# A change to a kernel

A Trainium2 kernel in Tile. Each change is traced through the code before it is run; then its result is given, and at the end why.

## The inputs

From the reference program:

~~~python
D_MODEL = 1024
BATCH = 1
SEQ = 512
DEPTH = 1
HEAD_DIM = 64
NSA_HEADS = 8
NSA_KV_HEADS = 2
SWA_HEADS = 8
SWA_KV_HEADS = 2
N_HEADS = NSA_HEADS + SWA_HEADS
MIX_WIDTH = N_HEADS * HEAD_DIM
CMP_LEN = 32
CMP_STRIDE = 16
CMP_HIDDEN = 128
SEL_LEN = 64
N_SEL = 16
NSA_WINDOW = 512
NSA_Q_BLOCK = 64
SWA_WINDOW = 128
SWA_Q_BLOCK = 128
D_FF = 2816
CONV_W = 3
PLE_DIM = 256
RMS_EPS = 1e-6
NEG_INF = -1e30
FORCE_BONUS = 1e6
NSA_Q_W = NSA_HEADS * HEAD_DIM
NSA_KV_W = NSA_KV_HEADS * HEAD_DIM
NSA_GATE_W = 3 * NSA_HEADS
SWA_Q_W = SWA_HEADS * HEAD_DIM
SWA_KV_W = SWA_KV_HEADS * HEAD_DIM
IN_SPLITS = [NSA_Q_W] + [NSA_KV_W] * 6 + [NSA_GATE_W, SWA_Q_W, SWA_KV_W, SWA_KV_W]
IN_WIDTH = sum(IN_SPLITS)
IN_SPLIT_POINTS = [int(v) for v in np.cumsum(IN_SPLITS)[:-1]]
kernel_name = 'hybrid_nsa_swa_sink_convffn_block'
_drawn_inputs = setup_inputs
def setup_inputs(seed: int = 0) -> dict:
    key = jax.random.key(seed)
    ks = jax.random.split(key, 24)
    f32 = jnp.float32
    L = DEPTH
    def nrm(k, shape, scale):
        return jax.random.normal(k, shape, f32) * scale
    def gain(k):
        return 1.0 + 0.02 * jax.random.normal(k, (L, D_MODEL), f32)
    return {
        'x': nrm(ks[0], (BATCH, SEQ, D_MODEL), 1.0),
        'p': nrm(ks[1], (DEPTH, BATCH, SEQ, PLE_DIM), 1.0),
        'attn_pre_g': gain(ks[2]),
        'w_in': nrm(ks[3], (L, D_MODEL, IN_WIDTH), D_MODEL ** -0.5),
        'cmp_pe_k': nrm(ks[4], (L, CMP_LEN, HEAD_DIM), 0.02),
        'cmp_w1_k': nrm(ks[5], (L, CMP_LEN * HEAD_DIM, CMP_HIDDEN), (CMP_LEN * HEAD_DIM) ** -0.5),
        'cmp_w2_k': nrm(ks[6], (L, CMP_HIDDEN, HEAD_DIM), CMP_HIDDEN ** -0.5),
        'cmp_pe_v': nrm(ks[7], (L, CMP_LEN, HEAD_DIM), 0.02),
        'cmp_w1_v': nrm(ks[8], (L, CMP_LEN * HEAD_DIM, CMP_HIDDEN), (CMP_LEN * HEAD_DIM) ** -0.5),
        'cmp_w2_v': nrm(ks[9], (L, CMP_HIDDEN, HEAD_DIM), CMP_HIDDEN ** -0.5),
        'sinks': nrm(ks[10], (L, SWA_HEADS), 1.0),
        'w_o': nrm(ks[11], (L, MIX_WIDTH, D_MODEL), MIX_WIDTH ** -0.5),
        'attn_post_g': gain(ks[12]),
        'mlp_pre_g': gain(ks[13]),
        'w_gate_up': nrm(ks[14], (L, D_MODEL, 2 * D_FF), D_MODEL ** -0.5),
        'conv_w': nrm(ks[15], (L, CONV_W, D_FF), CONV_W ** -0.5),
        'conv_b': nrm(ks[16], (L, D_FF), 0.01),
        'w_down': nrm(ks[17], (L, D_FF, D_MODEL), D_FF ** -0.5),
        'mlp_post_g': gain(ks[18]),
        'w_ple': nrm(ks[19], (L, PLE_DIM, D_MODEL), PLE_DIM ** -0.5),
        'w_ple_gate': nrm(ks[20], (L, D_MODEL, D_MODEL), D_MODEL ** -0.5),
    }
def setup_inputs(seed=0):
    import zlib
    import numpy as np
    out = dict(_drawn_inputs(seed))
    spreads = {}
    factors = {'cmp_pe_k': 8.0,
     'cmp_pe_v': 6.058,
     'attn_post_g': 3.629,
     'mlp_pre_g': 3.42,
     'conv_b': 23.411,
     'mlp_post_g': 18.652}
    for name, (base, spread) in spreads.items():
        noise = np.random.default_rng([zlib.crc32(name.encode()), seed]).standard_normal(out[name].shape)
        drawn = base * np.exp(spread * noise) if base else spread * noise
        out[name] = __import__('jax').numpy.asarray(drawn.astype(out[name].dtype))
    for name, factor in factors.items():
        out[name] = (out[name] * factor).astype(out[name].dtype)
    return out
~~~

## The kernel

This version passes the check below.

~~~python
from contextlib import contextmanager
import numpy as np
import concourse.bass as bass
import concourse.tile as tile
from concourse import mybir
F32 = mybir.dt.float32
F32R = mybir.dt.float32r
I32 = mybir.dt.int32
AF = mybir.ActivationFunctionType
ALU = mybir.AluOpType
P = 128
T = 512
D = 1024
KC = D // P
NFF = 22
NQT = T // P
HD = 64
NCMP = 32
EPS = 1e-6
BIG = 1e34
SLOPES = [float(np.float32(2.0 ** (-(h + 1) / 2.0))) for h in range(16)]
C_GPRE, C_GPOST, C_GMLP, C_GMPOST = 0, 8, 16, 24
C_CW = 32
C_CB = C_CW + 3 * NFF
C_SINK = C_CB + NFF
C_PEK = C_SINK + 8
C_PEV = C_PEK + 16
NCOL = C_PEV + 16
URGENT = -100000
FILL = 100000
LATE = 200000
SLOTS = {"u": 23, "kn": 4, "p": 6, "pt": 3, "tt": 2}
YTAG = ["u"] * 11 + ["p"] * 6 + ["kn"] * 3 + ["pt"] * 2
TCARGS = dict(schedule_with_timeline_sim=True)
FILL_STEP = 650.0
RATES = [0.5, 0.5, 0.7, 0.7]
class Block:
    def __init__(self, tc, io, ctx):
        self.tc = tc
        self.nc = tc.nc
        self.io = io
        en = ctx.enter_context
        self.cp = en(tc.tile_pool(name="const", bufs=1))
        self.up = en(tc.tile_pool(name="u", bufs=1))
        self.wrp = en(tc.tile_pool(name="wr", bufs=2))
        self.whp = en(tc.tile_pool(name="wh", bufs=3))
        self.rp = en(tc.tile_pool(name="rb", bufs=2))
        self.sp = en(tc.tile_pool(name="s", bufs=4))
        self.tp = en(tc.tile_pool(name="tiny", bufs=2))
        self.pp = en(tc.tile_pool(name="ps", bufs=1, space=bass.MemoryType.PSUM))
        self.n = 0
        self.phase = "x"
        self.mark = {}
        self.fillers = []
        self.credit = 0.0
        self.rate = 1.0
        self.last = None
        self.pinned = None
    @contextmanager
    def prio(self, base):
        tc = self.tc
        keep = tc.cur_priority
        tc.cur_priority = max(base, self.mark.get(base, base))
        yield
        self.mark[base] = tc.cur_priority
        tc.cur_priority = keep
    def nm(self, s):
        self.n += 1
        return f"{self.phase}_{s}_{self.n}"
    def u(self, shape, dtype=F32, tag="u"):
        return self.up.tile(shape, dtype, tag=tag, name=self.nm("u"), bufs=SLOTS[tag])
    def s(self, shape, dtype=F32, tag="s"):
        return self.sp.tile(shape, dtype, tag=tag, name=self.nm("s"), bufs={"s": 4, "as": 2}[tag])
    def tiny(self, shape, tag, dtype=F32, bufs=2):
        return self.tp.tile(shape, dtype, tag=tag, name=self.nm(tag), bufs=bufs)
    def ps(self, tag):
        bufs = {"mm": 2, "s": 3, "t": 2, "o": 1}[tag]
        return self.pp.tile([P, T], F32, tag=tag, name=self.nm("ps" + tag), bufs=bufs)
    ROT = ["mm", "s", "t", "mm", "s", "t", "s", "o"]
    def weight(self, src, n=1024, hi="act", lo="dve"):
        nc = self.nc
        raw = self.wrp.tile([P, n], F32, tag="wr", name=self.nm("wr"))
        nc.sync.dma_start(raw, src)
        wt = self.whp.tile([P, 2, n], F32R, tag="wh", name=self.nm("wh"))
        if hi == "act":
            nc.scalar.activation(wt[:, 0, :], raw, AF.Copy)
        elif hi == "dve":
            nc.vector.tensor_copy(wt[:, 0, :], raw)
        else:
            nc.gpsimd.tensor_scalar(wt[:, 0, :], raw, 1.0, 1.0, op0=ALU.mult, op1=ALU.mult)
        eng = nc.vector if lo == "dve" else nc.gpsimd
        eng.tensor_sub(wt[:, 1, :], raw, wt[:, 0, :].bitcast(F32))
        return wt
    def mm3(self, ps, wt, off, x, start, stop):
        mm = self.nc.tensor.matmul
        hi = wt[:, 0, off : off + P]
        lo = wt[:, 1, off : off + P]
        self.pin(mm(ps, hi, x[:, 0, :], start=start, stop=False))
        mm(ps, hi, x[:, 1, :], start=False, stop=False)
        mm(ps, lo, x[:, 0, :], start=False, stop=stop)
    def pin(self, r):
        if self.pinned is not None:
            self.tc.add_manual_dep(r.ins, self.pinned.name, mybir.DependencyInfo(
                mybir.DependencyClass.NoSync, mybir.DependencyReason.DATA), reason="filler")
    def gemm_steps(self, ps, wt, xs, start=True, stop=True):
        n = len(xs)
        for i, x in enumerate(xs):
            self.mm3(ps, wt, i * P, x, start and i == 0, stop and i == n - 1)
            yield
    def gemm(self, *a, **k):
        for _ in self.gemm_steps(*a, **k):
            pass
    def fill(self, ns):
        self.credit += ns * self.rate
        while self.credit > 0 and self.fillers:
            self.credit -= FILL_STEP
            self.fill_step()
    def fill_step(self):
        phase, self.phase = self.phase, "fill"
        self.pinned = self.last
        try:
            next(self.fillers[0])
        except StopIteration:
            self.fillers.pop(0)
        self.pinned = None
        self.phase = phase
    def drain(self, gen):
        while any(f is gen for f in self.fillers):
            self.fill_step()
    def att(self, r):
        self.last = r.ins
        return r
    def rstd(self, acc, cname):
        with self.prio(URGENT):
            return self.rstd_(acc, cname)
    def rstd_(self, acc, cname):
        nc = self.nc
        ps = self.ps("t")
        for tb in range(NQT):
            nc.tensor.matmul(ps[:, tb : tb + 1], acc[:, tb * P : (tb + 1) * P], self.ones, start=True, stop=True)
        v = self.tiny([P, NQT], "rv")
        nc.vector.tensor_scalar(v, ps[:, 0:NQT], 1.0 / D, EPS, op0=ALU.mult, op1=ALU.add)
        sh = self.tiny([P, NQT], "rsh", I32)
        nc.vector.tensor_scalar(sh, v.bitcast(I32), 1, None, op0=ALU.logical_shift_right)
        y = self.cp.tile([P, NQT], F32, name=cname + "c")
        nc.vector.tensor_scalar(y.bitcast(I32), sh, -1.0, float(0x5F3759DF), op0=ALU.mult, op1=ALU.add)
        t = self.tiny([P, NQT], "rt")
        h = self.tiny([P, NQT], "rh")
        nc.vector.tensor_scalar(h, v, -0.5, None, op0=ALU.mult)
        for _ in range(3):
            nc.vector.tensor_mul(t, y, y)
            nc.vector.tensor_mul(t, t, h)
            nc.vector.scalar_tensor_tensor(y, t, 1.5, y, op0=ALU.add, op1=ALU.mult)
        pb = self.ps("t")
        for tb in range(NQT):
            nc.tensor.transpose(pb[:, tb * P : (tb + 1) * P], y[:, tb : tb + 1].broadcast_to([P, P]), self.ident)
        rb = self.rp.tile([P, T], F32, tag="rb", name=cname + "b")
        nc.vector.tensor_copy(rb, pb)
        return y, rb
    def square_acc(self, acc, src, first):
        nc = self.nc
        if first:
            nc.scalar.activation(acc, src, AF.Square)
        else:
            sq = self.s([P, T])
            nc.scalar.activation(sq, src, AF.Square)
            nc.vector.tensor_add(acc, acc, sq)
    def load_late(self, dst, src):
        self.tc.keep_in_program_order(self.nc.sync.dma_start(dst, src))
    def move(self, dst, src):
        self.nc.sync.dma_start(dst.bitcast(F32), src.bitcast(F32))
    def consts(self):
        nc, cp = self.nc, self.cp
        self.cols = cp.tile([P, NCOL], F32, name="cols")
        nc.scalar.dma_start(self.cols, self.io["cols"])
        self.ones = cp.tile([P, 1], F32, name="ones")
        nc.gpsimd.memset(self.ones, 1.0)
        self.ident = cp.tile([P, P], F32, name="ident")
        nc.gpsimd.memset(self.ident, 1.0)
        nc.gpsimd.affine_select(out=self.ident, in_=self.ident, compare_op=ALU.is_equal, fill=0.0, base=0,
                                pattern=[[-1, P]], channel_multiplier=1)
    def col(self, i):
        return self.cols[:, i : i + 1]
    def bias_tables(self):
        self.phase = "biastables"
        nc = self.nc
        fr = nc.gpsimd.to_reg(BIG)
        it = self.s([P, T], I32)
        nc.gpsimd.iota(it, pattern=[[-1, T]], base=T - P, channel_multiplier=1)
        dist = self.u([P, 7 * P])
        self.dist = dist[:, :T]
        nc.vector.tensor_copy(self.dist, it)
        nc.gpsimd.affine_select(out=self.dist, in_=self.dist, compare_op=ALU.is_ge, fill=fr, base=T - P,
                                pattern=[[-1, T]], channel_multiplier=1)
        self.dist_w = dist[:, T : 6 * P]
        nc.gpsimd.affine_select(out=self.dist_w, in_=self.dist[:, T - 2 * P :], compare_op=ALU.is_ge, fill=fr, base=-1,
                                pattern=[[1, 2 * P]], channel_multiplier=-1)
        ic = self.s([P, NQT, NCMP], I32)
        nc.gpsimd.iota(ic, pattern=[[P, NQT], [-16, NCMP]], base=-31, channel_multiplier=1)
        self.dist_c = dist[:, 6 * P :].rearrange("p (t n) -> p t n", n=NCMP)
        nc.vector.tensor_copy(self.dist_c, ic)
        nc.gpsimd.affine_select(out=self.dist_c, in_=self.dist_c, compare_op=ALU.is_ge, fill=fr, base=-31,
                                pattern=[[P, NQT], [-16, NCMP]], channel_multiplier=1)
        self.rowok = self.cp.tile([P, 1], F32, name="rowok")
        nc.gpsimd.affine_select(out=self.rowok, in_=self.ones, compare_op=ALU.is_ge, fill=0.0, base=-31,
                                pattern=[[0, 1]], channel_multiplier=1)
        self.nsink = self.cp.tile([P, 8], F32, name="nsink")
        nc.vector.tensor_scalar(self.nsink, self.cols[:, C_SINK : C_SINK + 8], -1.0, None, op0=ALU.mult)
        self.qscale = self.cp.tile([P, 8], F32, name="qscale")
        for h in range(16):
            sl = SLOPES[8 + h if h < 8 else h - 8]
            nc.gpsimd.memset(self.qscale[h % 2 * 64 : h % 2 * 64 + 64, h // 2 : h // 2 + 1], -(HD ** -0.5) / sl)
    def load_x(self):
        self.phase = "loadx"
        nc = self.nc
        self.xg = []
        self.wv = []
        acc = self.s([P, T])
        for c in range(KC):
            if c % 2 == 0:
                x2 = self.u([P, 2, T], F32, "p")
            xt = x2[:, c % 2, :]
            nc.sync.dma_start(xt, self.io["xT"][:, c, :])
            self.wv.append(self.weight(self.io["wv"][c], 408))
            g = self.u([P, 2, T], F32R)
            nc.scalar.activation(g[:, 0, :], xt, AF.Copy, scale=self.col(C_GPRE + c))
            nc.vector.scalar_tensor_tensor(g[:, 1, :], xt, self.col(C_GPRE + c), g[:, 0, :].bitcast(F32),
                                           op0=ALU.mult, op1=ALU.subtract)
            self.square_acc(acc, xt, c == 0)
            self.xg.append(g)
        self.xacc = acc
    def v_natural(self):
        self.phase = "vnatural"
        nc = self.nc
        NV = 408
        pv = [self.ps(t) for t in ("s", "s", "s", "o")]
        for c in range(KC):
            x = self.xg[c]
            hi, lo = self.wv[c][:, 0, :], self.wv[c][:, 1, :]
            for tb in range(NQT):
                ts = slice(tb * P, (tb + 1) * P)
                o = pv[tb][:, :NV]
                nc.tensor.matmul(o, x[:, 0, ts], hi, start=c == 0, stop=False)
                nc.tensor.matmul(o, x[:, 0, ts], lo, start=False, stop=False)
                nc.tensor.matmul(o, x[:, 1, ts], hi, start=False, stop=c == KC - 1)
        self.r1c, self.r1b = self.rstd(self.xacc, "r1")
        self.vs = []
        self.gate = self.cp.tile([P, NQT, 24], F32, name="gate")
        for tb in range(NQT):
            v = self.s([P, T])
            nc.scalar.activation(v[:, :NV], pv[tb][:, :NV], AF.Copy, scale=self.r1c[:, tb : tb + 1])
            vt = self.u([P, 6, 2, HD], F32R)
            vv = v[:, : 6 * HD].rearrange("p (k d) -> p k d", k=6)
            nc.vector.tensor_copy(vt[:, :, 0, :], vv)
            nc.vector.tensor_sub(vt[:, :, 1, :], vv, vt[:, :, 0, :].bitcast(F32))
            self.vs.append(vt)
            e = self.tiny([P, 24], "ge")
            nc.scalar.activation(e, v[:, 6 * HD : NV], AF.Exp, scale=-1.0)
            nc.vector.tensor_scalar(e, e, 1.0, None, op0=ALU.add)
            nc.vector.reciprocal(self.gate[:, tb, :], e)
    def proj_weight(self, f, lo="dve"):
        return self.weight(self.io["win"][f], lo=lo)
    def proj(self, wt, f=None):
        nc = self.nc
        ps = self.ps("mm")
        yield from self.gemm_steps(ps, wt, self.xg)
        v = self.s([P, T])
        if f is None:
            nc.vector.tensor_mul(v, ps, self.r1b)
        else:
            nc.vector.scalar_tensor_tensor(v, ps, self.qscale[:, f : f + 1], self.r1b, op0=ALU.mult, op1=ALU.mult)
        t = self.u([P, 2, T], F32R, "tt")
        nc.scalar.activation(t[:, 0, :], v, AF.Copy)
        nc.vector.tensor_sub(t[:, 1, :], v, t[:, 0, :].bitcast(F32))
        return t
    def proj_q(self, wt, f):
        t = yield from self.proj(wt, f)
        q = self.u([P, 2, T], F32R)
        self.move(q[0:64, 0, :], t[0:64, 0, :])
        self.move(q[64:128, 0, :], t[0:64, 1, :])
        self.move(q[0:64, 1, :], t[64:128, 1, :])
        self.move(q[64:128, 1, :], t[64:128, 0, :])
        self.q[f] = q
    def proj_k(self, wt, dst):
        t = yield from self.proj(wt)
        for g in range(2):
            for part in range(2):
                d = dst(g, part)
                for half in range(2):
                    self.move(d[half * 64 : half * 64 + 64, :], t[g * 64 : g * 64 + 64, part, :])
    def compress_in(self, w, c_pe):
        self.phase = "compress"
        self.phase = "compress"
        nc = self.nc
        wt = self.weight(w)
        ps = self.ps("mm")
        self.gemm(ps, wt, self.xg)
        NX = 66
        xf = self.s([P, KC, NX])
        pv = ps.rearrange("p (s c j) -> p s c j", c=KC, j=2)
        rv = self.r1b.rearrange("p (s c j) -> p s c j", c=KC, j=2)
        for g in range(2):
            gs = slice(g * 64, g * 64 + 64)
            for j in range(2):
                o = xf[j * 64 : j * 64 + 64, :, g * 32 : g * 32 + 32].rearrange("p c s -> p s c")
                nc.vector.tensor_mul(o, pv[gs, :, :, j], rv[gs, :, :, j])
        nc.vector.tensor_copy(xf[:, :, 64:66], self.cols[:, c_pe : c_pe + 16].rearrange("p (c j) -> p c j", j=2))
        xs = self.u([P, 2, T], F32R, "pt")
        xs2 = self.u([P, 2, T], F32R, "p")
        hi = xs.rearrange("p a t -> p (a t)")[:, : KC * NX].rearrange("p (c n) -> p c n", n=NX)
        lo = xs2.rearrange("p a t -> p (a t)")[:, : KC * NX].rearrange("p (c n) -> p c n", n=NX)
        nc.scalar.activation(hi, xf, AF.Copy)
        nc.vector.tensor_sub(lo, xf, hi.bitcast(F32))
        return hi, lo
    def compress(self, hi, lo, w1):
        self.phase = "compress"
        nc = self.nc
        NX = 66
        ps2 = self.ps("s")
        o = ps2[:NX, :256]
        for half in range(2):
            w1t = self.weight(w1[half])
            for cc in range(4):
                c = half * 4 + cc
                wh, wl = w1t[:, 0, cc * 256 : cc * 256 + 256], w1t[:, 1, cc * 256 : cc * 256 + 256]
                nc.tensor.matmul(o, hi[:, c, :], wh, start=c == 0, stop=False)
                nc.tensor.matmul(o, hi[:, c, :], wl, start=False, stop=False)
                nc.tensor.matmul(o, lo[:, c, :], wh, start=False, stop=c == KC - 1)
        rs = self.s([P, 256])
        nc.scalar.activation(rs[:NX], o, AF.Copy)
        pt = self.ps("t")
        nc.tensor.transpose(pt[:, 0:NX], rs[:NX, 0:128], self.ident[:NX, :NX])
        nc.tensor.transpose(pt[:, 128 : 128 + NX], rs[:NX, 128:256], self.ident[:NX, :NX])
        ab = self.s([P, 2, NX])
        nc.scalar.activation(ab, pt[:, 0:256].rearrange("p (a n) -> p a n", a=2)[:, :, :NX], AF.Copy)
        b = self.tiny([P, 1], "pb")
        nc.vector.tensor_add(b, ab[:, 0, 64:65], ab[:, 1, 65:66])
        h = self.tiny([P, 2, 31], "hpre", bufs=2)
        nc.vector.scalar_tensor_tensor(
            h, ab[:, 0, 0:64].rearrange("p (g n) -> p g n", g=2)[:, :, 0:31], b,
            ab[:, 1, 0:64].rearrange("p (g n) -> p g n", g=2)[:, :, 1:32], op0=ALU.add, op1=ALU.add)
        return h
    def compress_out(self, hk, hv):
        self.phase = "compressout"
        nc = self.nc
        w2 = self.cp.tile([P, 3 * HD], F32, name="w2")
        nc.sync.dma_start(w2, self.io["w2"])
        gk = self.tiny([P, 2, 31], "gk", bufs=1)
        gv = self.tiny([P, 2, 31], "gv", bufs=1)
        nc.scalar.activation(gk, hk, AF.Gelu_apprx_tanh)
        nc.scalar.activation(gv, hv, AF.Gelu_apprx_tanh)
        pk = self.ps("s")
        o = pk[:, 0:62].rearrange("p (g n) -> p g n", g=2)
        nc.tensor.matmul(o, w2[:, 0:128], gk, start=True, stop=True)
        for g in range(2):
            nc.tensor.matmul(pk[0:31, 128 + 64 * g : 192 + 64 * g], gv[:, g, :], w2[:, 128:192], start=True, stop=True)
        for g in range(2):
            z = [self.kn[g][i][:, 31:32] for i in range(2)]
            for a in z:
                nc.vector.memset(a.bitcast(F32), 0.0)
            hi, lo = self.kn[g][0][:, 0:31], self.kn[g][1][:, 0:31]
            nc.vector.tensor_scalar(hi, o[:, g, :], 1.0, None, op0=ALU.mult)
            nc.vector.tensor_sub(lo, o[:, g, :], hi.bitcast(F32))
        self.vc = self.cp.tile([NCMP, 2, 2, HD], F32R, name="vc")
        nc.vector.memset(self.vc.bitcast(F32), 0.0)
        pv = pk[0:31, 128:256].rearrange("p (g d) -> p g d", g=2)
        nc.vector.tensor_copy(self.vc[0:31, :, 0, :], pv)
        nc.vector.tensor_sub(self.vc[0:31, :, 1, :], pv, self.vc[0:31, :, 0, :].bitcast(F32))
    def transpose_split(self, srcs, rows=P):
        nc = self.nc
        pt = self.ps("t")
        for r, src in enumerate(srcs):
            self.att(nc.tensor.transpose(pt[:rows, r * P : (r + 1) * P], src, self.ident))
        t = self.u([P, 2, T], F32R, "pt")
        nc.scalar.activation(t[:rows, 0, :], pt[:rows], AF.Copy)
        nc.vector.tensor_sub(t[:rows, 1, :], pt[:rows], t[:rows, 0, :].bitcast(F32))
        return t
    def put_out(self, po, mix, qt):
        nc = self.nc
        up = self.s([P, T], F32, "as")
        nc.scalar.activation(up[0:64, :], po[64:128, :], AF.Copy)
        of = self.s([P, 2, P], F32, "as")
        pr = po[0:64, :].rearrange("p (c e q) -> p c e q", c=2, e=2)
        ur = up[0:64, :].rearrange("p (c e q) -> p c e q", c=2, e=2)
        for e in range(2):
            nc.vector.tensor_add(of[e * 64 : e * 64 + 64], pr[:, :, e, :], ur[:, :, e, :])
        ts = slice(qt * P, (qt + 1) * P)
        nc.scalar.activation(mix[0][:, :, ts], of, AF.Copy)
        nc.vector.tensor_sub(mix[1][:, :, ts], of, mix[0][:, :, ts].bitcast(F32))
    def scale_rows(self, ap, col):
        self.nc.gpsimd.tensor_scalar(ap, ap, col, 1.0, op0=ALU.mult, op1=ALU.mult)
    def pv(self, blocks, mix, qt):
        nc = self.nc
        po = self.ps("o")
        n = len(blocks)
        def product(i, t, rows, v):
            self.att(nc.tensor.matmul(po, v, t[:rows, 0, :], start=i == 0, stop=False))
            self.att(nc.tensor.matmul(po, v, t[:rows, 1, :], start=False, stop=i == n - 1))
        late = None
        for i, (srcs, rows, v) in enumerate(blocks):
            t = self.transpose_split(srcs, rows)
            if late is not None:
                product(*late)
            late = (i, t, rows, v)
            yield 602
        product(*late)
        self.put_out(po, mix, qt)
        yield 1000
    def score(self, ps, o, lhs, kh, kl):
        self.att(self.nc.tensor.matmul(o, lhs, kh, start=True, stop=False))
        self.att(self.nc.tensor.matmul(o, lhs, kl, start=False, stop=True))
    def swa_scores(self, u):
        self.phase = "swa"
        nc = self.nc
        g, qt = u["g"], u["qt"]
        kh, kl = self.ks
        n = P if qt == 0 else 2 * P
        k0 = 0 if qt == 0 else (qt - 1) * P
        b0 = P if qt == 0 else 0
        p = self.u([P, 4, 2 * P], F32, "p")
        nm = self.tiny([P, 4], "nm")
        for r in range(4):
            if r % 2 == 0:
                ps = self.ps("s")
            o = ps[:, r % 2 * 256 : r % 2 * 256 + 256]
            self.score(ps, o, self.q[4 + 2 * g + r // 2][:, r % 2, qt * P : (qt + 1) * P],
                       kh[:, g, k0 : k0 + 256], kl[:, g, k0 : k0 + 256])
            nc.vector.tensor_tensor_reduce(p[:, r, :n], o[:, :n], self.dist_w[:, b0:], op0=ALU.add, op1=ALU.min,
                                           scale=SLOPES[4 * g + r], scalar=3e38, accum_out=nm[:, r : r + 1])
            yield 70 + n
        ns = self.nsink[:, 4 * g : 4 * g + 4]
        nm2 = self.tiny([P, 4], "nm2")
        nc.vector.tensor_tensor(nm2, nm, ns, op=ALU.min)
        es = self.tiny([P, 4], "es")
        nc.vector.tensor_sub(es, nm2, ns)
        nc.scalar.activation(es, es, AF.Exp)
        sm = self.tiny([P, 4], "sm")
        for r in range(4):
            nc.scalar.activation(p[:, r, :n], p[:, r, :n], AF.Exp, bias=nm2[:, r : r + 1], scale=-1.0,
                                 accum_out=sm[:, r : r + 1])
        rc = self.tiny([P, 4], "rc")
        nc.vector.tensor_add(rc, sm, es)
        nc.vector.reciprocal(rc, rc)
        for r in range(4):
            self.scale_rows(p[:, r, :n], rc[:, r : r + 1])
        yield 400
        u["blocks"] = [
            ([p[:, r, b * P : (b + 1) * P] for r in range(4)], P,
             self.vs[k0 // P + b][:, 4 + g].rearrange("p a d -> p (a d)"))
            for b in range(n // P)
        ]
    def nsa_scores(self, u):
        self.phase = "nsa"
        nc = self.nc
        g, qt = u["g"], u["qt"]
        kh, kl = self.kn[g]
        n = (qt + 1) * P
        nm = self.tiny([P, 4, 3], "nnm")
        sm = self.tiny([P, 4, 3], "nsm")
        rc = self.tiny([P, 4, 3], "nrc")
        pc = self.tiny([P, 4, NCMP], "pc")
        pr = []
        per = max(1, 1024 // (2 * n))
        def scores(lhs, k0, w):
            ps = self.ps("s")
            self.score(ps, ps[:, :w], lhs, kh[:, k0 : k0 + w], kl[:, k0 : k0 + w])
            return ps
        def soft(dst, src, dist, r, b):
            nc.vector.tensor_tensor_reduce(dst, src, dist, op0=ALU.add, op1=ALU.min, scale=SLOPES[8 + 4 * g + r], scalar=3e38,
                                           accum_out=nm[:, r, b : b + 1])
            nc.scalar.activation(dst, dst, AF.Exp, bias=nm[:, r, b : b + 1], scale=-1.0,
                                 accum_out=sm[:, r, b : b + 1])
        for r in range(4):
            h = 4 * g + r
            lhs = self.q[2 * g + r // 2][:, r % 2, qt * P : (qt + 1) * P]
            if r % per == 0:
                pk = self.u([P, per, 2, n], F32, "p")
            p = pk[:, r % per]
            pr.append(p)
            bias = self.dist[:, T - n :]
            cb = self.dist_c[:, qt, :]
            if n + NCMP <= T:
                ps = scores(lhs, 0, max(256, NCMP + n))
                soft(pc[:, r, :], ps[:, 0:NCMP], cb, r, 0)
                soft(p[:, 0, :n], ps[:, NCMP : NCMP + n], bias, r, 1)
            else:
                ps = scores(lhs, 0, 256)
                soft(pc[:, r, :], ps[:, 0:NCMP], cb, r, 0)
                ps = scores(lhs, NCMP, n)
                soft(p[:, 0, :n], ps[:, :n], bias, r, 1)
            yield 240 + n
            ps = scores(lhs, NCMP + T, max(256, n))
            soft(p[:, 1, :n], ps[:, :n], bias, r, 2)
            nc.vector.reciprocal(rc[:, r], sm[:, r])
            nc.vector.tensor_mul(rc[:, r], rc[:, r], self.gate[:, qt, 3 * h : 3 * h + 3])
            for b in range(2):
                self.scale_rows(p[:, b, :n], rc[:, r, b + 1 : b + 2])
            yield 240 + n
        if qt == 0:
            nc.vector.tensor_scalar(rc[:, :, 0], rc[:, :, 0], self.rowok, None, op0=ALU.mult)
        nc.vector.tensor_mul(pc, pc, rc[:, :, 0:1].broadcast_to([P, 4, NCMP]))
        blocks = [([pr[r][:, b, kb * P : (kb + 1) * P] for r in range(4)], P,
                   self.vs[kb][:, 2 * b + g].rearrange("p a d -> p (a d)")) for b in range(2) for kb in range(qt + 1)]
        blocks.append(([pc[:, r, :] for r in range(4)], NCMP, self.vc[:, g].rearrange("p a d -> p (a d)")))
        u["blocks"] = blocks
    def mix_tiles(self):
        return [self.u([P, 2, T], F32R) for _ in range(2)]
    def together(self, a, b):
        gens = [(x, n) for x, n in (a, b) if x is not None]
        done = [0] * len(gens)
        alive = [True] * len(gens)
        while any(alive):
            k = min((k for k in range(len(gens)) if alive[k]), key=lambda k: (done[k] + 1) / gens[k][1])
            try:
                ns = next(gens[k][0])
                done[k] += 1
                self.fill(ns)
            except StopIteration:
                alive[k] = False
    def attention(self):
        io = self.io
        run = lambda gen: [None for _ in gen]
        self.q = {}
        mix = [None] * 4
        self.load_x()
        self.v_natural()
        ck = self.compress_in(io["win"][11], C_PEK)
        cv = self.compress_in(io["win"][12], C_PEV)
        self.kn = [[self.u([P, NCMP + 2 * T], F32R, "kn") for i in range(2)] for g in range(2)]
        self.bias_tables()
        self.phase = "projk"
        run(self.proj_k(self.proj_weight(9), lambda g, part: self.kn[g][part][:, NCMP : NCMP + T]))
        hk = self.compress(*ck, io["w1k"])
        hv = self.compress(*cv, io["w1v"])
        self.compress_out(hk, hv)
        self.phase = "projk"
        run(self.proj_k(self.proj_weight(10), lambda g, part: self.kn[g][part][:, NCMP + T :]))
        self.phase = "projq"
        for f in range(2):
            run(self.proj_q(self.proj_weight(f), f))
        self.ks = [self.u([P, 2, T], F32R) for _ in range(2)]
        ahead = []
        def weights(fs):
            for f in fs:
                ahead.append(self.proj_weight(f, "pool"))
                yield
        def tile_filler(f):
            def gen():
                while len(ahead) < 2 and next(feed, 0) is None:
                    pass
                wt = ahead.pop(0)
                if f == 8:
                    yield from self.proj_k(wt, lambda g, part: self.ks[part][:, g, :])
                else:
                    yield from self.proj_q(wt, f)
            return gen()
        order = [2, 3, 8, 4, 5, 6, 7]
        feed = weights(order)
        qf = {f: tile_filler(f) for f in order}
        self.fillers = [qf[f] for f in order]
        units = [dict(kind="n", g=g, qt=qt) for g in range(2) for qt in (3, 0, 2, 1)]
        units += [dict(kind="s", g=g, qt=qt) for g in range(2) for qt in (3, 0, 2, 1)]
        before = None
        for i, u in enumerate(units + [None]):
            sc = None
            if u is not None:
                k = u["g"] + (0 if u["kind"] == "n" else 2)
                need = [[], [2, 3], [8, 4, 5], [6, 7]][k]
                for f in need:
                    self.drain(qf[f])
                if mix[k] is None:
                    mix[k] = self.mix_tiles()
                self.rate = RATES[k]
                u["mix"] = mix[k]
                sc = (self.nsa_scores(u), 8) if u["kind"] == "n" else (self.swa_scores(u), 5)
            bp = None
            if before is not None:
                bp = (self.pv(before["blocks"], before["mix"], before["qt"]), len(before["blocks"]) + 1)
            self.together(sc or (None, 1), bp or (None, 1))
            if i == NQT * 2:
                self.mix = []
                for k in range(2):
                    self.mix += [(mix[k][0][:, i, :], mix[k][1][:, i, :]) for i in range(2)]
                self.fillers.append(self.out_proj_first())
            before = u
        while self.fillers:
            self.fill_step()
        for k in range(2, 4):
            self.mix += [(mix[k][0][:, i, :], mix[k][1][:, i, :]) for i in range(2)]
    def mixmm(self, ps, wt, ks):
        mm = self.nc.tensor.matmul
        for n, k in enumerate(ks):
            hi, lo = wt[:, 0, n * P : (n + 1) * P], wt[:, 1, n * P : (n + 1) * P]
            xh, xl = self.mix[k]
            self.pin(mm(ps, hi, xh, start=n == 0, stop=False))
            mm(ps, hi, xl, start=False, stop=False)
            mm(ps, lo, xh, start=False, stop=n == len(ks) - 1)
            yield
    def out_proj_first(self):
        nc, io = self.nc, self.io
        self.mo = [self.u([P, 2, T]) for _ in range(4)]
        w = lambda c: self.weight(io["wo"][c][:, : 4 * P], 4 * P, lo="pool")
        wts = [w(0)]
        for c in range(KC):
            if c + 1 < KC:
                wts.append(w(c + 1))
            ps = self.ps("mm")
            yield from self.mixmm(ps, wts[c], range(4))
            nc.scalar.activation(self.mo[c // 2][:, c % 2, :], ps, AF.Copy)
    def out_proj(self):
        self.phase = "outproj"
        nc, io = self.nc, self.io
        acc = self.s([P, T])
        for c in range(KC):
            wt = self.weight(io["wo"][c][:, 4 * P :], 4 * P)
            ps = self.ps("mm")
            for _ in self.mixmm(ps, wt, range(4, 8)):
                pass
            m = self.mo[c // 2][:, c % 2, :]
            nc.vector.tensor_add(m, m, ps)
            self.square_acc(acc, m, c == 0)
        self.e = self.ple_tiles(0, 4)
        _, r = self.rstd(acc, "r2")
        self.x1 = []
        self.h2 = []
        acc = self.s([P, T])
        for j in range(4):
            x1 = self.u([P, 2, T])
            self.load_late(x1, io["xT"][:, 2 * j : 2 * j + 2, :])
            for i in range(2):
                c = 2 * j + i
                m = self.mo[j][:, i, :]
                nc.vector.scalar_tensor_tensor(m, m, self.col(C_GPOST + c), r, op0=ALU.mult, op1=ALU.mult)
                nc.vector.tensor_add(x1[:, i, :], x1[:, i, :], m)
                h = self.u([P, 2, T], F32R)
                nc.scalar.activation(h[:, 0, :], x1[:, i, :], AF.Copy, scale=self.col(C_GMLP + c))
                nc.vector.scalar_tensor_tensor(h[:, 1, :], x1[:, i, :], self.col(C_GMLP + c), h[:, 0, :].bitcast(F32),
                                               op0=ALU.mult, op1=ALU.subtract)
                self.h2.append(h)
                self.square_acc(acc, x1[:, i, :], c == 0)
            self.x1.append(x1)
        self.acc3 = acc
    def ple_tiles(self, c0, c1):
        self.phase = "pletiles"
        nc, io = self.nc, self.io
        pt = self.u([P, 2, T], F32, "tt")
        self.load_late(pt, io["pT"])
        ph = [self.u([P, 2, T], F32R, t) for t in ("tt", "u")]
        for k in range(2):
            nc.scalar.activation(ph[k][:, 0, :], pt[:, k, :], AF.Copy)
            nc.vector.tensor_sub(ph[k][:, 1, :], pt[:, k, :], ph[k][:, 0, :].bitcast(F32))
        wt = self.weight(io["wple"][c0 // 4])
        e = [self.u([P, 2, T], F32, ("u" if c0 else t)) for t in ("pt", "u")]
        for i in range(4):
            ps = self.ps("mm")
            for k in range(2):
                self.mm3(ps, wt, (i * 2 + k) * P, ph[k], k == 0, k == 1)
            nc.scalar.activation(e[i // 2][:, i % 2, :], ps, AF.Copy)
        return e
    def mlp_tile(self, j, pa, pu):
        nc = self.nc
        a = self.am[j % 2]
        nc.vector.tensor_mul(a[:, 2:], pa, self.r3)
        c0 = self.s([P, T])
        w = lambda k: self.col(C_CW + 3 * j + k)
        nc.scalar.activation(c0, a[:, 2 : T + 2], AF.Identity, bias=self.col(C_CB + j), scale=w(2))
        nc.vector.scalar_tensor_tensor(c0, a[:, 1 : T + 1], w(1), c0, op0=ALU.mult, op1=ALU.add)
        nc.vector.scalar_tensor_tensor(c0, a[:, 0:T], w(0), c0, op0=ALU.mult, op1=ALU.add)
        nc.scalar.activation(c0, c0, AF.Gelu_apprx_tanh)
        nc.gpsimd.tensor_mul(c0, c0, self.r3)
        nc.vector.tensor_mul(c0, pu, c0)
        y = self.u([P, 2, T], F32R, YTAG[j])
        nc.scalar.activation(y[:, 0, :], c0, AF.Copy)
        nc.vector.tensor_sub(y[:, 1, :], c0, y[:, 0, :].bitcast(F32))
        self.y.append(y)
    def mlp_up(self):
        self.phase = "mlpup"
        nc, io = self.nc, self.io
        am = self.u([P, 2, T + 2], F32, "kn")
        self.am = [am[:, i, :] for i in range(2)]
        for a in self.am:
            nc.gpsimd.memset(a[:, 0:2], 0.0)
        self.y = []
        ROT = self.ROT
        NB = 2
        wts = [self.weight(io["gu"][i]) for i in range(NB)]
        pss = [self.ps(ROT[i]) for i in range(NB)]
        for k in range(KC):
            for i in range(NB):
                self.mm3(pss[i], wts[i], k * P, self.h2[k], k == 0, k == KC - 1)
        _, self.r3 = self.rstd(self.acc3, "r3")
        for j in range(NB // 2):
            self.mlp_tile(j, pss[2 * j], pss[2 * j + 1])
        n = NB
        for j in range(NB // 2, NFF):
            pp = []
            for i in range(2):
                wt = self.weight(io["gu"][2 * j + i])
                ps = self.ps(ROT[n % 8])
                n += 1
                self.gemm(ps, wt, self.h2)
                pp.append(ps)
            self.mlp_tile(j, pp[0], pp[1])
    def mlp_down(self):
        self.phase = "mlpdown"
        nc, io = self.nc, self.io
        acc = self.s([P, T])
        yo = [self.u([P, 2, T]) for _ in range(4)]
        for c in range(KC):
            ps = self.ps(self.ROT[c % 8])
            k = 0
            for n in (8, 8, 6):
                wt = self.weight(io["down"][c][:, k * P : (k + n) * P], n * P)
                self.gemm(ps, wt, self.y[k : k + n], k == 0, k + n == NFF)
                k += n
            m = yo[c // 2][:, c % 2, :]
            nc.vector.tensor_copy(m, ps)
            self.square_acc(acc, m, c == 0)
        self.e += self.ple_tiles(4, 8)
        _, r = self.rstd(acc, "r4")
        self.x2 = []
        for c in range(KC):
            m = yo[c // 2][:, c % 2, :]
            x = self.x1[c // 2][:, c % 2, :]
            nc.vector.scalar_tensor_tensor(m, m, self.col(C_GMPOST + c), r, op0=ALU.mult, op1=ALU.mult)
            nc.vector.tensor_add(x, x, m)
            h = self.u([P, 2, T], F32R)
            nc.scalar.activation(h[:, 0, :], x, AF.Copy)
            nc.vector.tensor_sub(h[:, 1, :], x, h[:, 0, :].bitcast(F32))
            self.x2.append(h)
    def ple_gate(self):
        self.phase = "plegate"
        nc, io = self.nc, self.io
        for c in range(KC):
            wt = self.weight(io["wpg"][c])
            ps = self.ps(self.ROT[c % 8])
            self.gemm(ps, wt, self.x2)
            s = self.s([P, T])
            nc.scalar.activation(s, ps, AF.Sigmoid)
            nc.vector.tensor_mul(s, s, self.e[c // 2][:, c % 2, :])
            o = self.s([P, T])
            nc.vector.tensor_add(o, s, self.x1[c // 2][:, c % 2, :])
            nc.sync.dma_start(io["out"][c * P : (c + 1) * P, :], o)
    def run(self):
        self.consts()
        self.attention()
        self.tc.cur_priority = LATE
        self.out_proj()
        self.mlp_up()
        self.mlp_down()
        self.ple_gate()
def build(tc, io):
    from contextlib import ExitStack
    with ExitStack() as ctx:
        Block(tc, io, ctx).run()
def tiles(w):
    k, f = w.shape
    return np.ascontiguousarray(w.reshape(k // P, P, f // P, P).transpose(2, 1, 0, 3).reshape(f // P, P, k))
def layout(a):
    x = a["x"][0]
    w = a["w_in"][0]
    chunked = lambda m: np.ascontiguousarray(m.T.reshape(-1, P, T).transpose(1, 0, 2))
    colmat = lambda v: v.reshape(-1, P).T
    pe = lambda p: p.reshape(2, KC, P).transpose(2, 1, 0).reshape(P, 16)
    cols = np.concatenate([
        colmat(a["attn_pre_g"][0]), colmat(a["attn_post_g"][0]), colmat(a["mlp_pre_g"][0]), colmat(a["mlp_post_g"][0]),
        a["conv_w"][0].reshape(3, NFF, P).transpose(2, 1, 0).reshape(P, 3 * NFF), colmat(a["conv_b"][0]),
        np.broadcast_to(a["sinks"][0], (P, 8)), pe(a["cmp_pe_k"][0]), pe(a["cmp_pe_v"][0]),
    ], axis=1)
    win = tiles(np.concatenate([w[:, 0:512], w[:, 1304:1816], w[:, 1816:1944], w[:, 768:896], w[:, 1024:1152],
                                w[:, 512:640], w[:, 640:768]], axis=1))
    wv = np.concatenate([w[:, 896:1024], w[:, 1152:1280], w[:, 1944:2072], w[:, 1280:1304]], axis=1)
    wv = wv.reshape(KC, P, 408)
    w1 = lambda m: m.reshape(2, 2, 4, P, P).transpose(1, 3, 2, 0, 4).reshape(2, P, 1024)
    gu = tiles(a["w_gate_up"][0])
    gu = np.stack([gu[:NFF], gu[NFF:]], axis=1).reshape(2 * NFF, P, D)
    wple = tiles(a["w_ple"][0]).reshape(2, 4, P, 256).transpose(0, 2, 1, 3).reshape(2, P, 1024)
    k2, v2 = a["cmp_w2_k"][0], a["cmp_w2_v"][0]
    r = {
        "xT": chunked(x), "pT": chunked(a["p"][0, 0]), "cols": cols, "win": win, "wv": wv,
        "w1k": w1(a["cmp_w1_k"][0]), "w1v": w1(a["cmp_w1_v"][0]), "w2": np.concatenate([k2, k2, v2], axis=1),
        "wo": tiles(a["w_o"][0]), "gu": gu, "down": tiles(a["w_down"][0]), "wple": wple, "wpg": tiles(a["w_ple_gate"][0]),
    }
    return {k: np.ascontiguousarray(v) for k, v in r.items()}
def kernel(**inputs):
    import concourse.bacc as _bacc
    from concourse.bass_utils import run_bass_kernel_spmd as _run
    data = layout({k: np.asarray(v) for k, v in inputs.items()})
    nc = _bacc.Bacc("TRN2", target_bir_lowering=False, num_devices=1)
    arrays, io = {}, {}
    for name, a in data.items():
        arrays[f"in_{name}_dram"] = a
        io[name] = nc.dram_tensor(f"in_{name}_dram", a.shape, mybir.dt.from_np(a.dtype), kind="ExternalInput").ap()
    io["out"] = nc.dram_tensor("out_0_dram", (D, T), F32, kind="ExternalOutput").ap()
    with tile.TileContext(nc, **TCARGS) as tc:
        build(tc, io)
    r = _run(nc, [arrays], core_ids=[0])
    return np.ascontiguousarray(r.results[0]["out_0_dram"].T)[None]
~~~

## The check

Each version is built for the chip and then run in the instruction-level simulator with its race detector on. The run must end, and the outputs must be finite and agree with the reference within bounds. A version can fail by a data race, a semaphore race, a deadlock, NaN or inf, wrong values, a read of memory that it has not written, or a refusal by the build. The simulator fills memory that was never written with NaN and refuses most reads of bytes that still belong to an earlier tile. Tile gives a tile its slot at its first write; tiles of one tag take their slots in the order in which the code first writes them, while other ready work may be reordered; a deadlock over slots is found when the kernel is built.

## Change 1, to the kernel above

~~~diff
--- before.py
+++ after.py
@@ -30,7 +30,7 @@
 FILL = 100000
 LATE = 200000
 SLOTS = {"u": 23, "kn": 4, "p": 6, "pt": 3, "tt": 2}
-YTAG = ["u"] * 11 + ["p"] * 6 + ["kn"] * 3 + ["pt"] * 2
+YTAG = ["u"] * 14 + ["p"] * 6 + ["pt"] * 2
 TCARGS = dict(schedule_with_timeline_sim=True)
 FILL_STEP = 650.0
 RATES = [0.5, 0.5, 0.7, 0.7]
@@ -77,24 +77,27 @@
         bufs = {"mm": 2, "s": 3, "t": 2, "o": 1}[tag]
         return self.pp.tile([P, T], F32, tag=tag, name=self.nm("ps" + tag), bufs=bufs)
     ROT = ["mm", "s", "t", "mm", "s", "t", "s", "o"]
-    def weight(self, src, n=1024, hi="act", lo="dve"):
+    def weight(self, src, n=1024, hi="act", lo="dve", tag=None):
         nc = self.nc
         raw = self.wrp.tile([P, n], F32, tag="wr", name=self.nm("wr"))
         nc.sync.dma_start(raw, src)
-        wt = self.whp.tile([P, 2, n], F32R, tag="wh", name=self.nm("wh"))
+        if tag is None:
+            wt = self.whp.tile([P, 2, n], F32R, tag="wh", name=self.nm("wh"))
+            whi, wlo = wt[:, 0, :], wt[:, 1, :]
+        else:
+            whi, wlo = self.u([P, n], F32R, tag), self.u([P, n], F32R, tag)
         if hi == "act":
-            nc.scalar.activation(wt[:, 0, :], raw, AF.Copy)
+            nc.scalar.activation(whi, raw, AF.Copy)
         elif hi == "dve":
-            nc.vector.tensor_copy(wt[:, 0, :], raw)
+            nc.vector.tensor_copy(whi, raw)
         else:
-            nc.gpsimd.tensor_scalar(wt[:, 0, :], raw, 1.0, 1.0, op0=ALU.mult, op1=ALU.mult)
+            nc.gpsimd.tensor_scalar(whi, raw, 1.0, 1.0, op0=ALU.mult, op1=ALU.mult)
         eng = nc.vector if lo == "dve" else nc.gpsimd
-        eng.tensor_sub(wt[:, 1, :], raw, wt[:, 0, :].bitcast(F32))
-        return wt
+        eng.tensor_sub(wlo, raw, whi.bitcast(F32))
+        return whi, wlo
     def mm3(self, ps, wt, off, x, start, stop):
         mm = self.nc.tensor.matmul
-        hi = wt[:, 0, off : off + P]
-        lo = wt[:, 1, off : off + P]
+        hi, lo = wt[0][:, off : off + P], wt[1][:, off : off + P]
         self.pin(mm(ps, hi, x[:, 0, :], start=start, stop=False))
         mm(ps, hi, x[:, 1, :], start=False, stop=False)
         mm(ps, lo, x[:, 0, :], start=False, stop=stop)
@@ -157,14 +160,15 @@
         rb = self.rp.tile([P, T], F32, tag="rb", name=cname + "b")
         nc.vector.tensor_copy(rb, pb)
         return y, rb
-    def square_acc(self, acc, src, first):
-        nc = self.nc
+    def square_acc(self, acc, src, first, eng=None):
+        nc = self.nc
+        eng = eng or nc.vector
         if first:
             nc.scalar.activation(acc, src, AF.Square)
         else:
             sq = self.s([P, T])
             nc.scalar.activation(sq, src, AF.Square)
-            nc.vector.tensor_add(acc, acc, sq)
+            eng.tensor_add(acc, acc, sq)
     def load_late(self, dst, src):
         self.tc.keep_in_program_order(self.nc.sync.dma_start(dst, src))
     def move(self, dst, src):
@@ -236,7 +240,7 @@
         pv = [self.ps(t) for t in ("s", "s", "s", "o")]
         for c in range(KC):
             x = self.xg[c]
-            hi, lo = self.wv[c][:, 0, :], self.wv[c][:, 1, :]
+            hi, lo = self.wv[c]
             for tb in range(NQT):
                 ts = slice(tb * P, (tb + 1) * P)
                 o = pv[tb][:, :NV]
@@ -322,7 +326,7 @@
             w1t = self.weight(w1[half])
             for cc in range(4):
                 c = half * 4 + cc
-                wh, wl = w1t[:, 0, cc * 256 : cc * 256 + 256], w1t[:, 1, cc * 256 : cc * 256 + 256]
+                wh, wl = (part[:, cc * 256 : cc * 256 + 256] for part in w1t)
                 nc.tensor.matmul(o, hi[:, c, :], wh, start=c == 0, stop=False)
                 nc.tensor.matmul(o, hi[:, c, :], wl, start=False, stop=False)
                 nc.tensor.matmul(o, lo[:, c, :], wh, start=False, stop=c == KC - 1)
@@ -590,7 +594,7 @@
     def mixmm(self, ps, wt, ks):
         mm = self.nc.tensor.matmul
         for n, k in enumerate(ks):
-            hi, lo = wt[:, 0, n * P : (n + 1) * P], wt[:, 1, n * P : (n + 1) * P]
+            hi, lo = (part[:, n * P : (n + 1) * P] for part in wt)
             xh, xl = self.mix[k]
             self.pin(mm(ps, hi, xh, start=n == 0, stop=False))
             mm(ps, hi, xl, start=False, stop=False)
@@ -611,6 +615,11 @@
         self.phase = "outproj"
         nc, io = self.nc, self.io
         acc = self.s([P, T])
+        self.x1 = []
+        for j in range(4):
+            x1 = self.u([P, 2, T], F32, "kn")
+            self.load_late(x1, io["xT"][:, 2 * j : 2 * j + 2, :])
+            self.x1.append(x1)
         for c in range(KC):
             wt = self.weight(io["wo"][c][:, 4 * P :], 4 * P)
             ps = self.ps("mm")
@@ -621,12 +630,10 @@
             self.square_acc(acc, m, c == 0)
         self.e = self.ple_tiles(0, 4)
         _, r = self.rstd(acc, "r2")
-        self.x1 = []
         self.h2 = []
         acc = self.s([P, T])
         for j in range(4):
-            x1 = self.u([P, 2, T])
-            self.load_late(x1, io["xT"][:, 2 * j : 2 * j + 2, :])
+            x1 = self.x1[j]
             for i in range(2):
                 c = 2 * j + i
                 m = self.mo[j][:, i, :]
@@ -637,8 +644,7 @@
                 nc.vector.scalar_tensor_tensor(h[:, 1, :], x1[:, i, :], self.col(C_GMLP + c), h[:, 0, :].bitcast(F32),
                                                op0=ALU.mult, op1=ALU.subtract)
                 self.h2.append(h)
-                self.square_acc(acc, x1[:, i, :], c == 0)
-            self.x1.append(x1)
+                self.square_acc(acc, x1[:, i, :], c == 0, nc.gpsimd)
         self.acc3 = acc
     def ple_tiles(self, c0, c1):
         self.phase = "pletiles"
@@ -650,7 +656,7 @@
             nc.scalar.activation(ph[k][:, 0, :], pt[:, k, :], AF.Copy)
             nc.vector.tensor_sub(ph[k][:, 1, :], pt[:, k, :], ph[k][:, 0, :].bitcast(F32))
         wt = self.weight(io["wple"][c0 // 4])
-        e = [self.u([P, 2, T], F32, ("u" if c0 else t)) for t in ("pt", "u")]
+        e = [self.u([P, 2, T], F32, ("u" if c0 else t)) for t in ("pt", "tt")]
         for i in range(4):
             ps = self.ps("mm")
             for k in range(2):
@@ -659,13 +665,13 @@
         return e
     def mlp_tile(self, j, pa, pu):
         nc = self.nc
-        a = self.am[j % 2]
-        nc.vector.tensor_mul(a[:, 2:], pa, self.r3)
+        a = self.s([P, T])
+        nc.vector.tensor_mul(a, pa, self.r3)
         c0 = self.s([P, T])
         w = lambda k: self.col(C_CW + 3 * j + k)
-        nc.scalar.activation(c0, a[:, 2 : T + 2], AF.Identity, bias=self.col(C_CB + j), scale=w(2))
-        nc.vector.scalar_tensor_tensor(c0, a[:, 1 : T + 1], w(1), c0, op0=ALU.mult, op1=ALU.add)
-        nc.vector.scalar_tensor_tensor(c0, a[:, 0:T], w(0), c0, op0=ALU.mult, op1=ALU.add)
+        nc.scalar.activation(c0, a, AF.Identity, bias=self.col(C_CB + j), scale=w(2))
+        for k in (1, 2):
+            nc.vector.scalar_tensor_tensor(c0[:, k:], a[:, : T - k], w(2 - k), c0[:, k:], op0=ALU.mult, op1=ALU.add)
         nc.scalar.activation(c0, c0, AF.Gelu_apprx_tanh)
         nc.gpsimd.tensor_mul(c0, c0, self.r3)
         nc.vector.tensor_mul(c0, pu, c0)
@@ -676,14 +682,10 @@
     def mlp_up(self):
         self.phase = "mlpup"
         nc, io = self.nc, self.io
-        am = self.u([P, 2, T + 2], F32, "kn")
-        self.am = [am[:, i, :] for i in range(2)]
-        for a in self.am:
-            nc.gpsimd.memset(a[:, 0:2], 0.0)
         self.y = []
         ROT = self.ROT
-        NB = 2
-        wts = [self.weight(io["gu"][i]) for i in range(NB)]
+        NB = 4
+        wts = [self.weight(io["gu"][i], tag="p" if i < 3 else None) for i in range(NB)]
         pss = [self.ps(ROT[i]) for i in range(NB)]
         for k in range(KC):
             for i in range(NB):
@@ -717,6 +719,7 @@
             nc.vector.tensor_copy(m, ps)
             self.square_acc(acc, m, c == 0)
         self.e += self.ple_tiles(4, 8)
+        self.wg = [self.weight(io["wpg"][c], tag="u" if c < 2 else None) for c in range(4)]
         _, r = self.rstd(acc, "r4")
         self.x2 = []
         for c in range(KC):
@@ -731,10 +734,15 @@
     def ple_gate(self):
         self.phase = "plegate"
         nc, io = self.nc, self.io
+        NB = 4
+        pss = [self.ps(self.ROT[c]) for c in range(KC)]
+        for k in range(KC):
+            for c in range(NB):
+                self.mm3(pss[c], self.wg[c], k * P, self.x2[k], k == 0, k == KC - 1)
         for c in range(KC):
-            wt = self.weight(io["wpg"][c])
-            ps = self.ps(self.ROT[c % 8])
-            self.gemm(ps, wt, self.x2)
+            ps = pss[c]
+            if c >= NB:
+                self.gemm(ps, self.weight(io["wpg"][c]), self.x2)
             s = self.s([P, T])
             nc.scalar.activation(s, ps, AF.Sigmoid)
             nc.vector.tensor_mul(s, s, self.e[c // 2][:, c % 2, :])
~~~

### Trace

1. Hunks in order.
   - `YTAG` becomes 14 "u", 6 "p", 2 "pt" (22 entries). `SLOTS` stays u 23, kn 4, p 6, pt 3, tt 2.
   - `weight` returns a pair. With `tag` set, the two halves are separate `[P, n]` tiles of that tag.
   - `mm3`, `v_natural`, `compress` and `mixmm` take the pair.
   - `square_acc` gets `eng`. The h2 loop passes `nc.gpsimd`.
   - `out_proj` puts its four `x1` tiles in "kn" and loads them first.
   - `ple_tiles(0, 4)` puts its second `e` tile in "tt" instead of "u".
   - `mlp_tile` drops the padded `am` tiles. `a` is an "s" tile and the taps write `c0[:, k:]`.
   - `mlp_up` uses NB = 4, with three weights in "p" and one in "wh".
   - `mlp_down` prepares four `wpg` weights: two in "u", two in "wh".
   - `ple_gate` interleaves four groups over PSUM tiles named by `ROT`.

2. Pair unpacking. `self.wv[c]` holds (hi, lo) of 408 columns. `wh, wl = (part[...] for part in w1t)` is consumed at once with the current `cc`, and `mixmm` does the same with `n`. The halves sit at the same columns as before. Tagged tiles have n = 1024, so 4096 bytes each, equal to a `[P, 2, T]` slot. Closed by the shapes.

3. Convolution edges. For k = 1, `c0[:, 1:] += a[:, :T-1] * w(1)`. For k = 2, `c0[:, 2:] += a[:, :T-2] * w(0)`. The earlier form read two zero columns at the left, so columns 0 and 1 receive the same sums. Input and output of the in-place operand coincide exactly. Every element of `c0` is first written by the Identity activation over all of T. Values are unchanged.

4. GpSimd accumulate. `eng.tensor_add(acc, acc, sq)` has all operands in SBUF "s" tiles. The Trainium skill's PSUM page bars GpSimd only from PSUM. Each core reads its own partitions, and Tile supplies the waits across engines. Legal.

5. `x1` in "kn". Its four tiles of 4096 bytes fit slots of (32 + 1024) × 4 = 4224 bytes. The earlier holders are the four `self.kn` tiles, last read in the NSA units, which do not depend on `x1`. The former "kn" users `am` and three `y` tiles are gone. Four live tiles on four slots through `ple_gate`: closed.

6. "u" in `out_proj` and `mlp_up`. `out_proj` holds 8 mix + 4 `mo` + 1 `ph[1]` + 8 `h2` = 21 of 23. `mlp_up` holds 8 `h2` + 14 `y` = 22 of 23. Fits.

7. "p" and PSUM in `mlp_up`. Three weights × 2 halves = 6 "p" tiles, released after the first k loop. The six "p" `y` tiles (j = 14 to 19) come later. PSUM tags of the first four groups are mm, s, t, mm. `rstd` then takes "t" for `ps`, beside `pss[2]`, and its `pb` waits until `v` has read `ps`. No cycle, since that read needs nothing from `pb`. For "s", `acc3` frees after its `rstd`, before the `mlp_tile` writes need it.

8. "tt" in the first `ple_tiles`. Two slots, A and B. `pt = self.u([P, 2, T], F32, "tt")` takes A. `ph[0]` takes B. `e[1]`, from `("pt", "tt")`, is the third "tt" tile, first written at i = 2. By then `ph[0]` and `ph[1]` can both have been made from `pt`, so A can be freed and given to `e[1]`. The first call completes: its `ph[0]` frees B after the last mm3 at i = 3.

9. How long does `e[1]` stay live? `self.e = self.ple_tiles(0, 4)` stores it at index 1, and `ple_gate` reads `self.e[c // 2]` for c = 2 and 3. So one "tt" slot stays held from `out_proj` into `ple_gate`. The "pt" tag holds `e[0]` plus `y` 20 and 21, three of three, which fits.

10. The second call, `self.e += self.ple_tiles(4, 8)`, is traced before `ple_gate`. `pt` is "tt" and takes B through `self.load_late(pt, io["pT"])`. Next, `ph` is built with `for t in ("tt", "u")`, so `ph[0]` is "tt" again. Its first write is `nc.scalar.activation(ph[k][:, 0, :], pt[:, k, :], AF.Copy)` with k = 0. A is held by `e[1]`. B is held by `pt`, which this very instruction reads. Only A could be given to `ph[0]`.

11. Could reordering release `e[1]` first? The release needs `nc.vector.tensor_mul(s, s, self.e[c // 2][:, c % 2, :])` at c = 2 and 3, so the finished groups on `self.x2[0..7]`. The `x2` tiles are `h = self.u([P, 2, T], F32R)`, tag "u". In "u" order, the second call's `e[2]` and `e[3]` (`"u" if c0`) come before them, as do the four halves of `self.wg[0]` and `self.wg[1]`. The first write of `e[2]` is the copy of a `ps` filled by `mm3(..., ph[k], k == 0, k == 1)`, starting with `ph[0]`. First writes within one tag follow code order, so no `x2` tile gets its slot before `e[2]`.

12. The cycle: `ph[0]` waits for `e[1]`'s slot. `e[1]` waits for the `ple_gate` multiplies at c = 2 and 3. Those wait for `x2`. `x2` waits in "u" behind `e[2]`, and `e[2]` waits for matmuls on `ph[0]`. Free "u" slots do not help, since the order blocks and not the count. The unchanged version kept `e[1]` in "u", so both "tt" slots were free for the second call.

13. Remaining places. "wh" has three slots for `wple`, `wg[2]` and `wg[3]`: enough, but none breaks the cycle. "u" at the end would hold 4 `yo` + 2 `e` + 4 weight halves + 8 `x2` = 18, once `y` is gone. `ple_gate`'s names count mm 2, s 3, t 2, o 1, eight banks, with groups 0 to 3 in separate banks, so no `start` clears another group's bits.

14. Weighing. Values, engines, sizes and PSUM use close. The one fault is slot exhaustion in "tt" at the second `ple_tiles`, certain on every schedule that obeys the first-write order. It should surface at build time as a slot deadlock, before any simulated value exists.

Verdict before the run: it deadlocks (chance of passing: 3 in 100).

### Result

The version deadlocked.

~~~text
DeadlockException: Deadlock detected!
Tile pletiles_u_909_5443 (needed by I-5445, InstActivation from kernel.py::656) is waiting for a slot of tag 'tt' of pool 'u' (bufs=2); all of that tag's slots are held by pletiles_u_606_3007, pletiles_u_908_5441.
Tile pletiles_wr_925_5500 (needed by I-5501, InstDMACopy from kernel.py::83) is waiting for a slot of tag 'wr' of pool 'wr' (bufs=2); all of that tag's slots are held by pletiles_wr_919_5488, pletiles_wr_922_5494.
If the tiles on a line above must be live at the same time, raise bufs= for their tag or give some of them another tag.
  line 803, in kernel: with tile.TileContext(nc, **TCARGS) as tc:
~~~

## Trying a fix

Steps 8 to 12 found this fault: `pletiles_u_909_5443` is the second call's `ph[0]`, and the holders 606 and 908 are `e[1]` and `pt`. The `wr` line follows from it: `wg[2]` waits behind `wg[0]` and `wg[1]`, queued after `e[2]`. Moving `e[1]` back to "u" frees "tt".

~~~diff
--- before.py
+++ after.py
@@ -657,5 +657,5 @@
             nc.vector.tensor_sub(ph[k][:, 1, :], pt[:, k, :], ph[k][:, 0, :].bitcast(F32))
         wt = self.weight(io["wple"][c0 // 4])
-        e = [self.u([P, 2, T], F32, ("u" if c0 else t)) for t in ("pt", "tt")]
+        e = [self.u([P, 2, T], F32, ("u" if c0 else t)) for t in ("pt", "u")]
         for i in range(4):
             ps = self.ps("mm")
~~~

Each call then needs only `pt` and `ph[0]` in "tt". The new cost is one "u" slot: 8 `h2`, 14 `y` and `e[1]` make exactly 23 of 23. In `mlp_down` the `h2` slots cover `yo`, `ph[1]`, `e[2]` and `e[3]`; the `wg` halves wait only for `y` to be released by earlier matmuls. What follows the old stop, chiefly the interleaved gate, has never run, which leaves a small risk. Chance of passing: 91 in 100.

The patched version passed the check.

The pass confirms that the build finishes and values agree within bounds; the patched version was not run on a chip. It cures the fault and gives up only the change's move of `e[1]` out of "u". The forecast's "wait only for `y`" is too narrow: the eight `h2` slots less seven leave one for a `wg` half, and `ph[1]` frees another. No single hunk was tested alone.

## Why change 1 failed

The rule is slot order: a tile takes its slot at its first write, tiles of one tag are first written in code order, and a held slot returns only after the tile's last access, here its last reader. It comes from Tile's allocation, and a deadlock over it is found while the kernel is built.

On a chip. The build stops while the instructions are being ordered, so no program exists and nothing reaches a chip.

The trace in hindsight. Step 10 decided it, and steps 11 and 12 closed the cycle through the order of "u". The trace did not foresee the "wr" line, although step 11 lists the halves of `self.wg[0]` and `self.wg[1]` among the "u" tiles that come before `x2`. In the patched version the counts of step 6 rise by one, to 22 and 23 of 23, and the 18 of step 13 becomes 19. Its pass settles for the checker the points of steps 2 to 7 and 13 taken together: convolution edges, the accumulation with `nc.gpsimd`, `x1` in "kn", the "p" weights and the PSUM groups. The trace named no second fault, and the patched run showed none.

To carry over. When a long-lived result moves into a small tag used by a helper that is called again before that result is last read, count the helper's simultaneous tiles of that tag on the later call. If they do not fit beside the result, check whether the result's last reader waits, by data or by the order of any tag, for the tile that finds no slot.
